# A change to a kernel

A Trainium2 kernel in Tile. Each change is traced through the code before it is run; then its result is given, and at the end why.

## The inputs

From the reference program:

~~~python
D_MODEL = 1024
BATCH = 1
SEQ = 1024
DEPTH = 1
RWKV_WIDTH = D_MODEL // 2
RWKV_HEAD = 64
RWKV_HEADS = RWKV_WIDTH // RWKV_HEAD
DECAY_RANK = 64
AAA_RANK = 64
GATE_RANK = 128
RWKV_SPLITS = (RWKV_WIDTH, 2 * RWKV_WIDTH, 3 * RWKV_WIDTH,
               3 * RWKV_WIDTH + DECAY_RANK, 3 * RWKV_WIDTH + DECAY_RANK + AAA_RANK)
N_RWKV_COLS = 3 * RWKV_WIDTH + DECAY_RANK + AAA_RANK + GATE_RANK
LNX_EPS = 64e-5
S5_WIDTH = D_MODEL // 2
S5_GROUP = 16
S5_GROUPS = S5_WIDTH // S5_GROUP
S5_STATE = 64
STEP_MIN = 1e-3
STEP_MAX = 1e-1
N_IN_COLS = N_RWKV_COLS + S5_WIDTH + 2 * D_MODEL
D_FF = 256 * ((8 * D_MODEL // 3 + 255) // 256)
CONV_WIDTH = 3
NORM_EPS = 1e-6
kernel_name = 'hybrid_rwkv7_s5_gated_merge_convffn'
~~~

The reference program's inputs, by name, type and shape:

~~~text
x: float32 [1, 1024, 1024]
norm_mix_pre: float32 [1, 1024]
norm_mix_post: float32 [1, 1024]
norm_ffn_pre: float32 [1, 1024]
norm_ffn_post: float32 [1, 1024]
w_in: float32 [1, 1024, 4352]
b_gate: float32 [1, 2048]
rwkv_shift_mu: float32 [1, 1792]
rwkv_w0: float32 [1, 512]
rwkv_w2: float32 [1, 64, 512]
rwkv_a0: float32 [1, 512]
rwkv_a2: float32 [1, 64, 512]
rwkv_g2: float32 [1, 128, 512]
rwkv_k_k: float32 [1, 512]
rwkv_k_a: float32 [1, 512]
rwkv_r_k: float32 [1, 8, 64]
rwkv_lnx_w: float32 [1, 512]
rwkv_lnx_b: float32 [1, 512]
s5_a_re: float32 [1, 32, 64]
s5_a_im: float32 [1, 32, 64]
s5_b_re: float32 [1, 32, 64, 16]
s5_b_im: float32 [1, 32, 64, 16]
s5_c_re: float32 [1, 32, 16, 64]
s5_c_im: float32 [1, 32, 16, 64]
s5_d: float32 [1, 512]
s5_log_step: float32 [1, 32]
s5_w_glu: float32 [1, 512, 512]
s5_b_glu: float32 [1, 512]
w_branch_rwkv: float32 [1, 512, 1024]
w_branch_s5: float32 [1, 512, 1024]
w_out: float32 [1, 1024, 1024]
ffn_w_up: float32 [1, 1024, 5632]
ffn_conv_w: float32 [1, 3, 5632]
ffn_conv_b: float32 [1, 5632]
ffn_w_down: float32 [1, 2816, 1024]
~~~

## The kernel

This version passes the check below. Parts that the changes do not touch are left out, as marked.

~~~python
import math
from contextlib import ExitStack
import numpy as np
import concourse.bass as bass
import concourse.tile as tile
from concourse import mybir
F32 = mybir.dt.float32
F32R = mybir.dt.float32r
I32 = mybir.dt.int32
AF = mybir.ActivationFunctionType
ALU = mybir.AluOpType
AX = mybir.AxisListType
PSUM = bass.MemoryType.PSUM
DRAM = bass.MemoryType.DRAM
D = 1024
T = 1024
NK = D // 128
# ... lines 18 to 25 left out
VEC = {}
_o = 0
for _n, _c in (("g_mix_pre", 8), ("g_mix_post", 8), ("g_ffn_pre", 8), ("g_ffn_post", 8),
# ... lines 29 to 31 left out
    VEC[_n] = (_o, _c)
    _o += _c
NVEC = _o
CST = {}
# ... lines 36 to 60 left out
class Kern:
# ... lines 62 to 69 left out
    def nm(self, s):
        self.n += 1
        return f"{s}_{self.n}"
# ... lines 73 to 90 left out
    def chk(self, bufs=2):
# ... lines 92 to 94 left out
    def vec(self, name, i):
        o, _ = VEC[name]
        return self.vecs[:, o + i:o + i + 1]
# ... lines 98 to 100 left out
    def rsqrt(self, x, n, tag):
# ... lines 102 to 108 left out
        for _ in range(3):
# ... lines 110 to 113 left out
    def load_w(self, *srcs):
        nc = self.nc
        wh, wl = [], []
        with self.tc.high_priority(HPW):
            for src in srcs:
                for o in range(0, src.shape[1], 512):
                    n = min(512, src.shape[1] - o)
                    h = self.wp.tile([128, 512], F32R, tag="wh", name=self.nm("wh"), bufs=NWH)
                    l = self.wp.tile([128, 512], F32R, tag="wl", name=self.nm("wl"), bufs=NWL)
                    f = self.wp.tile([128, 512], F32, tag="wf", name=self.nm("wf"), bufs=NWF)
                    nc.sync.dma_start(f[:, :n], src[:, o:o + n])
                    nc.scalar.copy(h[:, :n], f[:, :n])
                    nc.vector.tensor_tensor(l[:, :n], f[:, :n], h[:, :n].bitcast(F32), ALU.subtract)
                    wh.append(h)
                    wl.append(l)
        return wh, wl
    def mm3_steps(self, ps, w, wk, xh, xl, ks=None, first=True, last=True):
        wh, wl = w
        ks = list(ks or range(len(xh)))
        for k in ks:
# ... lines 134 to 139 left out
            mm(ps, a, xh[k], start=a0, stop=False)
            mm(ps, a, xl[k], start=False, stop=False)
            mm(ps, b, xh[k], start=False, stop=z0)
            yield 0.68
    def skewed(self, tiles, xs, ks, late):
        xh, xl = [x[0] for x in xs], [x[1] for x in xs]
        ps = [self.gmp() for _ in tiles]
        ks = list(ks)
        for p, (w, _) in zip(ps, tiles):
            yield from self.mm3_steps(p, w, 0, xh, xl, ks[:-late], last=False)
        for p, (w, use) in zip(ps, tiles):
            yield from self.mm3_steps(p, w, 0, xh, xl, ks[-late:], first=False)
            use(p)
    def mm3(self, *args):
        for _ in self.mm3_steps(*args):
            pass
    def drive(self, lanes):
        lanes = [[prio, gen, 0.0] for prio, gen in lanes]
        while lanes:
            for lane in lanes:
                prio, gen, ready = lane
                if self.fill and not self.pause and self.credit < 0:
                    continue
                if ready() if callable(ready) else ready <= self.now:
                    with self.tc.high_priority(prio):
# ... lines 165 to 177 left out
    def background(self):
        while self.fill and not self.pause:
            with self.tc.high_priority(self.fill_prio):
                c = next(self.fill[0], None)
# ... lines 182 to 185 left out
            self.fill.pop(0)
# ... lines 187 to 190 left out
    def split(self, hi, lo, x, eng=None):
        self.nc.scalar.copy(hi, x)
        (eng or self.nc.vector).tensor_tensor(lo, x, hi.bitcast(F32), ALU.subtract)
    def split_half(self, hi, lo, x, eng=None):
        self.nc.scalar.mul(hi, x, 0.5)
        self.nc.vector.scalar_tensor_tensor(lo, x, 0.5, hi.bitcast(F32), ALU.mult, ALU.subtract)
    def hsplit(self, x, k, hp, half=False, eng=None):
        hi = hp.tile([128, 512], F32R, tag=f"hh{k}", name=self.nm("hh"), bufs=1)
        lo = hp.tile([128, 512], F32R, tag=f"hl{k}", name=self.nm("hl"), bufs=1)
        (self.split_half if half else self.split)(hi, lo, x, eng or self.nc.vector)
        return hi, lo
    def sumsq(self, ss, sq, first):
        for tb in range(4):
            self.nc.tensor.matmul(ss[:, tb:tb + 1], sq[:, tb * 128:(tb + 1) * 128], self.ones1,
                                  start=first and tb == 0, stop=True, skip_group_check=True)
    def tm(self):
        return self.nrt.tile([128, 512], F32, tag="Tm", name=self.nm("tm"), bufs=NTM)
    def tx(self):
        return self.nrm.tile([128, 512], F32, tag="Tx", name=self.nm("tx"), bufs=NTX)
    def square_into(self, acc, x):
        sq = self.tm()
        self.nc.scalar.activation(sq, x, AF.Square)
        if acc is not None:
            self.nc.vector.tensor_tensor(sq, sq, acc, ALU.add)
        return sq
    def rstd(self, ss, eps, scale):
        v = self.small.tile([128, 4], F32, tag="rv", name=self.nm("rv"), bufs=2)
        self.nc.vector.tensor_scalar(v, ss[:, :4], scale, eps, ALU.mult, ALU.add)
        return self.rsqrt(v, 4, "nr")
    def spread(self, bc, y):
        for tb in range(4):
            self.nc.tensor.matmul(bc[:, tb * 128:(tb + 1) * 128], y[:, tb:tb + 1].to_broadcast([128, 128]),
                                  self.cst("ident"), start=tb == 0, stop=True, skip_group_check=True)
    def setup(self):
        nc = self.nc
# ... lines 226 to 232 stand in the diff
        self.edge = self.const.tile([128, 4 * FT], F32, name="edge")
        self.hpi = self.const.tile([128, 1], F32, name="hpi")
        nc.gpsimd.memset(self.hpi, math.pi / 2)
        o, n = VEC["mu"]
        self.mu1 = self.const.tile([128, n], F32, name="mu1")
        nc.vector.tensor_scalar(self.mu1, self.vecs[:, o:o + n], -1.0, 1.0, ALU.mult, ALU.add)
        self.hb = {}
        for name in ("b_gate", "w0", "a0", "b_glu"):
            o, n = VEC[name]
            t = self.const.tile([128, n], F32, name="hb_" + name)
            nc.vector.tensor_scalar(t, self.vecs[:, o:o + n], 0.5, None, ALU.mult)
            self.hb[name] = t
        o, n = VEC["k_a"]
        self.ka_h = self.const.tile([128, n], F32, name="ka_h")
        self.ka_1 = self.const.tile([128, n], F32, name="ka_1")
        nc.vector.tensor_scalar(self.ka_h, self.vecs[:, o:o + n], 0.5, None, ALU.mult)
        nc.vector.tensor_scalar(self.ka_1, self.vecs[:, o:o + n], -0.5, 1.0, ALU.mult, ALU.add)
    def s5_setup(self):
        nc, V = self.nc, self.nc.vector
        c = self.s5c
        a = self.a
        self.s5 = s = {}
        with self.tc.tile_pool(reuse_waits="tile", name="s5tmp", bufs=1) as pool:
            def sm(n=32, dt=F32):
                return pool.tile([128, n], dt, name=self.nm("sm"))
            lr, li, ls = sm(), sm(), sm()
            nc.scalar.dma_start(ls, a["s5_ls"])
            nc.scalar.dma_start(lr, a["s5_a"][0])
            nc.scalar.dma_start(li, a["s5_a"][1])
            def ts(x, s1, s2, o0, o1=None, out=None, n=32):
                y = out if out is not None else sm(n)
                if o1 is None:
# ... lines 265 to 279 left out
            def exp_parts(x):
# ... lines 281 to 288 left out
                k2 = tt(k, k1, ALU.subtract)
                out = []
                for kk in (k1, k2):
                    i = sm(dt=I32)
                    V.tensor_scalar(i, kk, 127.0, 2.0 ** 23, ALU.add, ALU.mult)
                    out.append(i.bitcast(F32))
# ... lines 295 to 313 left out
            rho = tt(rho1, t_, ALU.subtract)
            e = tt(rho1, rho, ALU.subtract)
            e = tt(e, t_, ALU.subtract)
# ... lines 317 to 319 left out
            def sincos(x):
# ... lines 321 to 324 left out
                nc.scalar.activation(co, ab, AF.Sin, bias=self.hpi, scale=-1.0)
# ... lines 326 to 328 left out
            xh = ts(rr, 0.5, None, ALU.mult)
            nc.scalar.activation(sh, xh, AF.Sin)
# ... lines 331 to 342 left out
            qi = tt(tt(u1, u2, ALU.subtract), rd, ALU.mult)
# ... lines 344 to 355 left out
            V.tensor_tensor(s["fl"], f, s["fh"], ALU.subtract)
# ... lines 357 to 360 left out
            wi = tt(u1, u2, ALU.subtract)
# ... lines 362 to 380 left out
            for w in (1, 2, 4):
# ... lines 382 to 388 left out
                V.tensor_tensor(ar[:, w + 1:2 * w + 1, :], t1, t2, ALU.subtract)
# ... lines 390 to 404 left out
    def s5_load(self, b):
        g8 = slice(b * 8, b * 8 + 8)
        self.s5w[b] = []
        for n, j in (("s5_b", 0), ("s5_b", 1), ("s5_c", 0), ("s5_c", 1)):
            t = self.s5c.tile([128, 8, 16], F32, tag=f"{n}{j}", name=self.nm(n), bufs=2)
            self.nc.sync.dma_start(t, self.a[n][j, :, g8, :])
            self.s5w[b].append(t)
    def s5_tables(self, b, d):
# ... lines 413 to 429 left out
        lin(bx, bre, bc_c(s["w4"]), bim, bc_c(s["w3"]), ALU.subtract, V)
# ... lines 431 to 448 left out
        V.tensor_tensor(cb[:, :, 1:9, :], cb[:, :, 1:9, :], ct2[:, :, 1:9, :], ALU.subtract)
        yield 0, T_TAB if b else T_TAB0
# ... lines 451 to 454 left out
        A.copy(wT[:, :, 0:2, :], ps.rearrange("p g (a n) -> p g a n", n=64))
# ... lines 456 to 462 left out
        A.copy(kpad[:, :, 7:15, :], ps[0:16].rearrange("p g (j c) -> p g j c", c=16))
        dg = self.s5p.tile([16, 8, 16], F32, tag="dg", name=self.nm("dg"))
        o, _ = CST["ident"]
# ... lines 466 to 477 left out
        V.tensor_tensor(ph, ph, cs, ALU.subtract)
# ... lines 479 to 481 left out
        V.tensor_tensor(ph, ph, cs, ALU.subtract)
        A.activation(cs, ph, AF.Abs)
        A.activation(sn, ph, AF.Sin, scale=SIN_SCALE)
        A.activation(cs, cs, AF.Sin, bias=self.hpi, scale=-SIN_SCALE)
        d.update(ca=ca, cb=cb, cs=cs, sn=sn, toep=toep, wT=wT)
        yield 1.8, T_TRIG
    def s5_batch(self, b, d, ys):
# ... lines 489 to 496 left out
        yield 0, T_US
        p1, p2 = (self.chk().rearrange("p (g n) -> p g n", n=128) for _ in range(2))
# ... lines 499 to 512 left out
        yield 3.6, T_SCAN
# ... lines 514 to 518 left out
        A.copy(y8, ps)
        for th in range(2):
# ... lines 521 to 527 left out
    def tg(self, tag, bufs, shape=(128, 512), dt=F32, pool=None):
# ... lines 529 to 539 left out
    def rwkv_front(self, d, u):
# ... lines 541 to 555 left out
        self.squared = A.activation(kk, k, AF.Square, scale=self.vec("k_k", p))
# ... lines 557 to 569 left out
        A.activation(pe[:, :, 1:65], c64(tz), AF.Exp, scale=-0.5 * CDEC)
        A.activation(tz, tz, AF.Exp, scale=0.5 * CDEC)
        G.tensor_copy(d["pt"][:, :, u], pe[:, :, 64])
        tk = self.tg("ld", NLD)
        A.activation(tk, ta, AF.Identity, bias=self.ka_1[:, p:p + 1], scale=self.ka_h[:, p:p + 1])
# ... lines 575 to 580 left out
        A.copy(c64(yb), y.unsqueeze(2).to_broadcast([128, 8, 64]))
        for tb in range(4):
            nc.tensor.transpose(kb[:, tb * 128:(tb + 1) * 128], yb[:, tb * 128:(tb + 1) * 128], self.cst("ident"))
        V.scalar_tensor_tensor(kk, k, self.vec("k_k", p), kb, ALU.mult, ALU.mult)
# ... lines 585 to 607 left out
        V.scalar_tensor_tensor(r, r, self.vec("r_k", p), tk, ALU.mult, ALU.mult)
# ... lines 609 to 614 left out
    def rwkv_nat(self, d):
# ... lines 616 to 621 left out
        for u in range(2):
            v = d["v"][u]
            for q in range(2):
# ... lines 625 to 627 left out
                A.copy(d["bkn"][:, u, 4 * q:4 * q + 4], ps)
# ... lines 629 to 637 left out
                for h in range(2):
                    A.copy(d["UV"][HS[1 - h], 4 * q:4 * q + 4, h, u], ps[HS[1 - h], :, HS[h]])
                yield 0.5, 0.8
    def rwkv_inv(self, d):
# ... lines 642 to 646 left out
        A.copy(x, self.cst("xinit").rearrange("p (s t) -> p s t", t=32).unsqueeze(1).to_broadcast([128, 2, 8, 32]))
# ... lines 648 to 665 left out
    def rwkv_level(self, d):
# ... lines 667 to 677 left out
        steps = ((lambda u, c, h: mm(p1[u][bot[h], c], gr[top[h], u, c, h, bot[h]], xz[top[h], u, c], start=c == 0, **kw),
                  lambda u, h: A.copy(xz[bot[h], u], p1[u][bot[h], 0:8])),
                 (lambda u, c, h: mm(p0[u][top[h], c], xz[bot[h], u, c], gr[bot[h], u, c, h, bot[h]], start=c == 0, **kw),
                  lambda u, h: A.copy(gr[top[h], u, :, h, bot[h]], p0[u][top[h], 0:8])))
# ... lines 682 to 691 left out
    def rwkv_chain(self, d):
# ... lines 693 to 701 left out
        def values(pg, c, u):
            for _, h, sl, ot in uh[0:2]:
                mm(pg[sl, u], gr[ot, u, c, h, sl], UV[ot, (c + h) % 8, h, u], start=u == 0, **kw)
        def keep(pg):
            t = self.small.tile([128, 2, 64], F32, tag="p1", name=self.nm("p1"), bufs=2)
            A.copy(t, pg)
            return t
        _, pg, _ = banks()
# ... lines 710 to 713 left out
        for c in range(8):
# ... lines 715 to 718 left out
            for u in range(2):
                for _, h, sl, ot in uh[0:2]:
# ... lines 721 to 735 left out
            A.copy(UV[64:128, (c + 1) % 8, 1], pu[64:128])
# ... lines 737 to 740 left out
            for h in range(2):
                A.copy(d["yn"][o:o + 64, c // 2, :, h], py[HS[1 - h]])
# ... lines 743 to 747 left out
    def urgent(self, gen):
        while True:
            with self.tc.high_priority(HPN - HP2):
# ... lines 751 to 754 left out
    def rwkv_out(self, d):
        th = d["th"]
# ... lines 757 to 760 left out
        def factors(u):
            r = []
            for src in (d["bv"][u], self.TG[2 * d["g"] + u][:, o]):
                t = self.tg("ld", NLD)
                (G if final else nc.sync).dma_start(t, src)
                r.append(t)
# ... lines 767 to 773 left out
        V.tensor_tensor(yn, yn, mean.unsqueeze(2).to_broadcast([128, 16, 64]), ALU.subtract)
        var = self.small.tile([128, 16], F32, tag="lv", name=self.nm("lv"), bufs=2)
        for j in range(2):
            sq = self.tg("ld", NLD, (128, 8, 64))
            A.activation(sq, yn[:, 8 * j:8 * j + 8], AF.Square)
            V.tensor_reduce(var[:, 8 * j:8 * j + 8], sq, AX.X, ALU.add)
        V.tensor_scalar(var, var, 1.0 / 64, 64e-5, ALU.mult, ALU.add)
        y = self.rsqrt(var, 16, "or")
        V.tensor_tensor(yn, yn, y.unsqueeze(2).to_broadcast([128, 16, 64]), ALU.mult)
        yield 0, T_LF if final else T_LN
        for u in range(2):
            p = 2 * d["g"] + u
            ps = self.rp((128, 4, 128))
            for c in range(4):
                nc.tensor.transpose(ps[:, c], d["yn"][:, c, u], self.cst("ident"))
            y1 = self.tg("ld", NLD)
            A.activation(y1, ps.rearrange("p c t -> p (c t)"), AF.Identity, bias=self.vec("lnx_b", p),
                         scale=self.vec("lnx_w", p))
            for t, op in zip(ts[u] if final else factors(u), (ALU.add, ALU.mult)):
                V.tensor_tensor(y1, y1, t, op)
            if final:
                self.br[p] = self.pair(1, p)
                self.split(*self.br[p], y1)
            elif d["g"]:
                self.kept.append(y1)
            else:
                nc.sync.dma_start(self.YR[p][:, o], y1)
            yield 0.5, 0
    def inproj(self, *jobs, between=None):
        ws = [self.load_w(self.a["w_in"][mt]) for mt, _ in jobs]
        for th in (1, 0) if between else (0, 1):
            for w, (_, use) in zip(ws, jobs):
                ps = self.gmp()
                yield from self.mm3_steps(ps, w, 0, [h[0] for h in self.h[th]], [h[1] for h in self.h[th]])
# ... lines 808 to 827 stand in the diff
        y = self.rstd(ss, 1e-6, 1.0 / D)
# ... lines 829 to 834 stand in the diff
            h.append(self.hsplit(xs[k], k, self.hp[th]))
        self.h[th] = h
    def shifted(self, ps, mt, th):
        V = self.nc.vector
        y = self.ev()
        mu = self.vec("mu", mt)
        self.nc.scalar.activation(y, ps, AF.Identity, scale=self.mu1[:, mt:mt + 1])
        V.scalar_tensor_tensor(y[:, 1:512], ps[:, 0:511], mu, y[:, 1:512], ALU.mult, ALU.add)
        if th == 0:
            V.tensor_copy(self.last[:, mt:mt + 1], ps[:, 511:512])
        else:
            V.scalar_tensor_tensor(y[:, 0:1], self.last[:, mt:mt + 1], mu, y[:, 0:1], ALU.mult, ALU.add)
        return y
    def shifted_into(self, xs, mt):
        nc = self.nc
        def use(th, ps):
            y = self.shifted(ps, mt, th)
            if mt == 12:
                nc.scalar.activation(y[0:64], y[0:64], AF.Tanh)
            else:
                nc.scalar.activation(y, y, AF.Tanh, scale=0.5)
                nc.gpsimd.tensor_scalar(y, y, 1.0, 0.5, ALU.add, ALU.mult)
            xs.append((self.lx(), self.lx()))
            self.split(*xs[-1], y)
        return use
    def lowrank(self, xs, js):
        nc = self.nc
        for j, hb, dst in js:
            w = self.load_w(self.a["w_lr"][j])
            for th in range(2):
                for p in range(4):
                    ps = self.gmp()
                    yield from self.mm3_steps(ps, w, p, [xs[th][0]], [xs[th][1]])
                    t = self.ev()
                    if hb is None:
                        nc.scalar.copy(t, ps)
                    else:
                        nc.scalar.activation(t, ps, AF.Tanh, bias=self.hb[hb][:, p:p + 1], scale=0.5)
                    if dst is self.TZ:
                        nc.gpsimd.tensor_scalar(t, t, 1.0, 1.0, ALU.add, ALU.mult)
                    nc.gpsimd.dma_start(dst[p][:, th * 512:th * 512 + 512], t)
    def rkv(self, p):
        for mt in (4 + p, p, 8 + p):
            def use(th, ps):
                y = self.shifted(ps, mt, th)
                self.nc.gpsimd.dma_start(self.RKV[mt][:, th * 512:th * 512 + 512], y)
            yield from self.inproj((mt, use))
    def mix_in(self):
        def mixed(a, b, n):
            for i, c in enumerate(a):
                yield c
                if i % n == n - 1:
                    c = next(b, None)
                    if c is not None:
                        yield c
            yield from b
        self.load_u8(self.stored)
        xs = [[], []]
        yield from self.inproj((12, self.shifted_into(xs[0], 12)))
        yield from mixed(self.rkv(0), self.lowrank(xs[0], ((0, "w0", self.TZ), (1, "a0", self.TA))), 3)
        yield from self.inproj((13, self.shifted_into(xs[1], 13)))
        yield from mixed(self.rkv(1), self.lowrank(xs[1], ((2, None, self.TG),)), 4)
        self.mixed_in = True
        for p in (2, 3):
            yield from self.rkv(p)
    def gate_tiles(self, *ms):
        def use(m, th, ps):
            t = self.ev()
            self.nc.scalar.activation(t, ps, AF.Tanh, bias=self.hb["b_gate"][:, m:m + 1], scale=0.5)
            self.nc.gpsimd.dma_start(self.GT[m][:, th * 512:th * 512 + 512], t)
        yield from self.inproj(*((18 + m, lambda th, ps, m=m: use(m, th, ps)) for m in ms),
                               between=self.merge_values if 15 in ms else None)
# ... lines 907 to 920 stand in the diff
    def start(self, xp):
        tc = self.tc
        def go(gen, n=1):
            for _ in range(n):
# ... lines 925 to 939 stand in the diff
            self.nc.sync.dma_start(self.csts[:, 128:NCST], self.a["cst"][:, 128:NCST])
# ... lines 941 to 965 stand in the diff
        self.stored = 3
    def pair(self, where, k):
        hp = self.hp[where]
        return tuple(hp.tile([128, 512], F32R, tag=f"{n}{k}", name=self.nm(n), bufs=1) for n in ("hh", "hl"))
    def lx(self):
        return self.lxp.tile([128, 512], F32R, tag="lx", name=self.nm("lx"))
    def s5_y(self, t, b, th):
        self.nc.gpsimd.dma_start(t, self.YU[b][th].rearrange("c g j n -> (c g) j n"))
        y = self.nc.scalar.activation(t, t, AF.Gelu_apprx_tanh)
        if self.squared is not None:
            self.tc.add_manual_dep(y.ins, self.squared.ins.name, ORDER)
        return t.rearrange("p j n -> p n j")
    def s5_split(self, hi, lo, y):
        r = [x.rearrange("p (n j) -> p n j", j=8) for x in (hi, lo)]
        self.nc.scalar.copy(r[0], y)
        self.nc.vector.tensor_tensor(r[1], y, r[0].bitcast(F32), ALU.subtract)
    def glu_tile(self, m, xs, t, y, to, ahead=False):
        nc = self.nc
        w = self.load_w(self.a["w_glu"][m])
        if ahead:
            y = lambda v=y(): v
        ps = self.gmp()
        yield from self.mm3_steps(ps, w, 0, [x[0] for x in xs], [x[1] for x in xs])
        t3 = t.rearrange("p (n j) -> p n j", j=8)
        nc.scalar.activation(t, ps, AF.Tanh, bias=self.hb["b_glu"][:, m:m + 1], scale=0.5)
        nc.vector.scalar_tensor_tensor(t3, t3, 1.0, y(), ALU.add, ALU.mult)
        self.split_half(*to, t)
    def gate(self, j, m, th, br, t, out):
        nc = self.nc
        w = self.load_w(self.a["w_br"][j, m])
        (nc.gpsimd if th else nc.sync).dma_start(t, self.GT[8 * j + m][:, th * 512:th * 512 + 512])
        ps = self.gmp()
        yield from self.mm3_steps(ps, w, 0, [b[0] for b in br], [b[1] for b in br])
# ... lines 999 to 1003 left out
    def value(self, k, th):
        hh, hl = self.pair(1, k)
# ... lines 1006 to 1008 left out
    def merge_values(self):
        if not self.xs0:
            for b in range(4):
                y = self.hp[1].tile([128, 8, 64], F32, tag=f"hh{b}", name=self.nm("y"), bufs=1)
                y = self.s5_y(y, b, 0)
                self.xs0.append(self.pair(1, 4 + b))
# ... lines 1015 to 1017 left out
        for k in range(2):
            self.br0.append(self.value(k, 0))
        for k, y in enumerate(self.kept):
            self.br0.append(self.pair(1, 2 + k))
            self.split(*self.br0[-1], y)
    def merge(self, mg):
# ... lines 1024 to 1026 left out
        br, xs = self.br0, self.xs0
        yield 0
        first = []
        for i in range(NK + MGAP):
            if i < NK:
                first.append(self.hp[0].tile([128, 512], F32, tag=f"h{'lh'[i // 4]}{i % 4}", name=self.nm("hl"), bufs=1))
                yield from self.gate(0, i, 0, br[0:4], first[i], first[i])
            if MGAP <= i < MGAP + 4:
                m = i - MGAP
                br.append(self.pair(0, 4 + m))
                yield from self.glu_tile(m, xs, self.ev(), lambda: self.s5_y(self.ev(s8), m, 0), br[4 + m])
        for m in range(NK):
            mg.append(self.pair(1, (m + 4) % NK))
# ... lines 1040 to 1044 left out
    def s5_inputs(self, xs):
        s8 = (128, 8, 64)
        for b in range(4):
            y = self.s5_y(self.et(s8), b, 1)
            xs.append(self.slots("ex", b))
            self.s5_split(*xs[b], y)
    def s5_glu(self):
        s8, xs = (128, 8, 64), []
        self.br5 = [None] * 4
        def tile(m):
            self.br5[m] = self.slots("eb", m)
            yield from self.glu_tile(m, xs, self.et(), lambda: self.s5_y(self.et(s8), m, 1), self.br5[m], True)
        self.s5_inputs(xs)
        return [tile(m) for m in range(4)]
    def out_glu(self, mg):
        for m in range(NK):
            yield from self.outproj_tile(0, m, mg, self.mx0)
            for _ in range(2):
                if self.glu and m >= 4 and self.now >= self.glu_ready:
                    yield from self.glu.pop(0)
    def merge_s5(self, first):
        while self.glu:
            yield from self.glu.pop(0)
        for m in range(NK):
# ... lines 1069 to 1073 left out
            first.append(self.early.tile([128, 512], F32, tag=f"ex{m}", name=self.nm("e"), bufs=1))
# ... lines 1075 to 1080 left out
    def merge_rk(self, first, mg):
# ... lines 1082 to 1084 left out
        for m in range(NK):
            mg.append(self.slots("eb", m) if m < 4 else [self.t2(F32R), self.t2(F32R)])
            yield from self.merged_sum(0, m, 1, self.br, first[m], self.t2(), mg[m])
        self.merged = True
    def post_norm(self, src, y, th, gain, resid, store, squares=None):
        nc = self.nc
        o = slice(th * 512, th * 512 + 512)
        xs, sq = [], []
        def load(k):
            if k < NK:
                xs.append(self.tx())
# ... lines 1096 to 1098 left out
        bc = self.rp()
        self.spread(bc, y)
        yield 0.9, 0
        for k in range(NK):
            y = src[k]
            nc.vector.scalar_tensor_tensor(y, y, self.vec(gain, k), bc, ALU.mult, ALU.mult)
            (nc.vector if k % 2 or squares is not None else nc.gpsimd).tensor_tensor(y, y, xs[k], ALU.add)
            load(k + NTX)
            if squares is not None:
                sq.append(self.square_into(sq[-1] if sq and th == 0 else None, y))
# ... lines 1109 to 1111 left out
        if squares is not None:
            yield 0, T_N2 if th else T_N5
            for i, x in enumerate(sq if th else sq[-1:]):
                self.sumsq(squares, x, i == 0)
                yield 0.5, T_N4
    def outproj_tile(self, th, m, mg, mx):
        w = self.load_w(self.a["w_out"][m])
        ps = self.gmp()
        yield from self.mm3_steps(ps, w, 0, [x[0] for x in mg], [x[1] for x in mg])
        self.outproj_end(th, m, mx, ps)
    def outproj_end(self, th, m, mx, ps):
        nc, hp = self.nc, self.hp[th]
        y = hp.tile([128, 512], F32, tag=f"hl{m}", name=self.nm("mx"), bufs=1)
        nc.scalar.copy(y, ps)
        mx.append(y)
        sq = hp.tile([128, 512], F32, tag=f"hh{m}", name=self.nm("sq"), bufs=1)
        nc.scalar.activation(sq, y, AF.Square)
        if m:
            nc.vector.tensor_tensor(sq, sq, self.acc[th], ALU.add)
        self.acc[th] = sq
    def outproj(self, th, mg, mx):
        yield from self.skewed([(self.load_w(self.a["w_out"][m]), lambda ps, m=m: self.outproj_end(th, m, mx, ps))
                                for m in range(2)], mg, range(NK), 2)
        for m in range(2, NK):
            yield from self.outproj_tile(th, m, mg, mx)
    def mid_norms(self, th, mx):
# ... lines 1138 to 1154 left out
        bc = self.rp()
        self.spread(bc, y)
        yield 0.9, T_N1
        self.h[th] = [None] * NK
        for k in KORD:
# ... lines 1160 to 1163 left out
            nc.vector.scalar_tensor_tensor(y, mx[k], self.vec("g_ffn_pre", k), bc, ALU.mult, ALU.mult)
# ... lines 1165 to 1168 left out
    def prep_t(self):
        V, q = self.nc.vector, self.nc.sync
        def keep(n, j, x):
            hi, lo = [self.topp.tile([128, 512], F32R, tag=f"{c}{n}{j}", name=self.nm("t"), bufs=1) for c in "hl"]
            self.split(hi, lo, x)
            self.T[n].append((hi, lo))
        for j in range(4):
# ... lines 1176 to 1178 left out
            V.tensor_tensor(x, b12, b11, ALU.subtract)
            keep(0, j, x)
            V.tensor_tensor(b12, b22, b12, ALU.subtract)
            V.tensor_tensor(b22, b22, x, ALU.subtract)
            keep(1, j, b22)
        for j in range(4):
# ... lines 1185 to 1187 left out
            V.tensor_tensor(b21, b21, self.y1[4 + j], ALU.subtract)
            keep(3, j, b21)
    def ahead(self):
        for i in range(NFIRST + 2, FT):
            w = self.load_w(self.a["w_up"][i][:, 512:1024])
# ... lines 1193 to 1195 left out
            self.nc.scalar.copy(t, ps)
            self.nc.gpsimd.dma_start(self.AH[i], t)
    def conv1(self, ps, i, th):
# ... lines 1199 to 1201 left out
        nc.scalar.activation(y, ps, AF.Identity, bias=self.vec("cb", i), scale=self.vec("cw2", i))
        if th == 0:
            nc.vector.tensor_copy(e, ps[:, 510:512])
        for lag, nme in ((1, "cw1"), (2, "cw0")):
            w = self.vec(nme, i)
# ... lines 1207 to 1210 left out
    def up1_steps(self, i, th):
        w = self.load_w(self.a["w_up"][i])
        ps = self.gmp()
        yield from self.mm3_steps(ps, w, 0, [h[0] for h in self.h[th]], [h[1] for h in self.h[th]])
        return self.conv1(ps, i, th)
    def up1_pair(self, i, th):
        y = []
        yield from self.skewed([(self.load_w(self.a["w_up"][j]), lambda ps, j=j: y.append(self.conv1(ps, j, th)))
# ... lines 1219 to 1234 left out
    def fast_weights(self, i, a1):
        nc, V, hp = self.nc, self.nc.vector, self.hp[1]
        L, R = slice(0, 512), slice(512, 1024)
        def pair(n):
            return [self.upt(f"{c}{n}", F32R) for c in "hl"]
# ... lines 1240 to 1245 left out
        if a1 is None:
            a1 = {1: (two(r1[:, L], [x[:, L] for x in pair(0)]), 0)}
        V.tensor_tensor(s[:, L], r2[:, L], r2[:, R], ALU.add)
        V.tensor_tensor(s[:, R], s[:, L], r1[:, L], ALU.subtract)
        s12 = two(s, pair(1))
        V.tensor_tensor(r2[:, L], r1[:, L], r2[:, L], ALU.subtract)
        s3 = two(r2, pair(2))
        V.tensor_tensor(r1[:, R], r1[:, R], s[:, R], ALU.subtract)
# ... lines 1254 to 1256 left out
    def product(self, ps, w, xs, first):
        (wh, wl), o = w
        mm = self.nc.tensor.matmul
        for k, (xh, xl) in enumerate(xs):
            c = slice(o + k * 128, o + k * 128 + 128)
            mm(ps, wh[:, c], xh, start=first and k == 0, stop=False, skip_group_check=True)
            mm(ps, wh[:, c], xl, start=False, stop=False, skip_group_check=True)
            mm(ps, wl[:, c], xh, start=False, stop=k == 3, skip_group_check=True)
    def fast_up(self, begun):
        nc, V, A = self.nc, self.nc.vector, self.nc.scalar
        b22 = self.h[1][4:8]
        xs = {3: b22, 4: self.T[3], 5: self.T[0], 6: self.T[1], 7: self.T[2]}
        def keep(n, i, ps):
            t = self.hp[1].tile([128, 512], F32, tag=f"h{'hl'[i % 2]}{n}", name=self.nm("p"), bufs=1)
            A.copy(t, ps)
            return t
        def conv2(z, i):
            y = self.upt("y", bufs=3)
            A.activation(y, z, AF.Identity, bias=self.vec("cb", i), scale=self.vec("cw2", i))
            for lag, nme in ((1, "cw1"), (2, "cw0")):
                V.scalar_tensor_tensor(y[:, lag:], z[:, 0:1024 - lag], self.vec(nme, i), y[:, lag:], ALU.mult, ALU.add)
            return y
        def finish(d):
            i = d["i"]
            self.product(d["b"], d["w"][4], xs[4], False)
            A.copy(d["val"][:, 0:512], d["b"])
# ... lines 1283 to 1329 left out
    def down(self, dq0, dqf, dqt, dqa, dqs, dqb):
# ... lines 1331 to 1351 left out
        cA, cT, cS, cB = [[None] * ng for _ in range(4)]
# ... lines 1353 to 1365 left out
        def sub(o, x, y):
            V.tensor_tensor(o, x, y, ALU.subtract)
# ... lines 1368 to 1400 left out
        def step(op, q, m, ps, start, stop):
            (wh, wl), (xh, xl) = op
            c, x = slice(q * 512 + m * 128, q * 512 + m * 128 + 128), slice(q * 512, q * 512 + 512)
            mm(ps, wh[:, c], xh[:, x], start=start, stop=False, skip_group_check=True)
            mm(ps, wh[:, c], xl[:, x], start=False, stop=False, skip_group_check=True)
            mm(ps, wl[:, c], xh[:, x], start=False, stop=stop, skip_group_check=True)
# ... lines 1407 to 1422 left out
        def squares(th, x):
            sq = dqa.tile([128, 512], F32, tag="sq", name=self.nm("sq"), bufs=4)
            A.activation(sq, x, AF.Square)
            if acc[th] is not None:
                add(sq, sq, acc[th])
            acc[th] = sq
        def resid(th):
            xs = []
            for m in range(0, NK, 2):
                t = cache("T" if th == 0 else "A", (0, 1, 3, 4)[m // 2])
                for q in range(2):
                    x = t[:, q * 512:q * 512 + 512]
                    nc.sync.dma_start(x, self.X1[(m + q) * 128:(m + q) * 128 + 128, th * 512:th * 512 + 512])
                    xs.append(x)
            return xs
        def outputs(th, src, bc, xs):
            for m in OUTORD[th]:
                y = stage(0)[:, 0:512]
                V.scalar_tensor_tensor(y, src[m], self.vec("g_ffn_post", m), bc, ALU.mult, ALU.mult)
# ... lines 1442 to 1444 left out
        f = [[None] * NK for _ in range(2)]
        b, x = [bank(m) for m in range(4)], [bank(4 + m) for m in range(4)]
        def keep1(m):
            f[0][m] = ft(f"p{m}")
            A.copy(f[0][m], b[m])
# ... lines 1450 to 1452 left out
        def keep2(m):
            f[1][m] = ft(f"q{m}")
            A.copy(f[1][m], b[m])
        def c22(m):
            y = f[1][4 + m] = ft(f"r{m}")
            A.copy(y, b[m])
            add(y, y, x[m])
        def c21(m):
            y = f[0][4 + m] = ft(f"s{m}")
            A.copy(y, b[m])
            squares(0, y)
            squares(1, f[1][4 + m])
        def c12(m):
# ... lines 1466 to 1468 left out
            else:
                last.append(acc[1])
                acc[1] = None
                squares(1, f[1][m])
        def middle(g):
# ... lines 1474 to 1478 left out
            elif g == 1:
                bc = bank(1)
                self.spread(bc, d["y"])
                d["bc"] = dq0.tile([128, 512], F32, tag="bc", name=self.nm("bc"), bufs=1)
                A.copy(d["bc"], bc)
            elif g == 3:
                outputs(0, f[0], d["bc"], d["xs"])
# ... lines 1486 to 1498 left out
        bc = bank(3)
        self.spread(bc, y)
        outputs(1, f[1], bc, d["xs1"])
    def build(self):
        tc, nc = self.tc, self.nc
        with tc.tile_pool(reuse_waits="tile", name="const", bufs=1) as self.const, tc.tile_pool(reuse_waits="tile", name="small", bufs=1) as self.small, \
# ... lines 1505 to 1515 left out
            self.H0 = [dr(f"H0{k}", (128, 512)) for k in range(NK)]
# ... lines 1517 to 1520 left out
            with tc.manual_schedule(engines={mybir.EngineType.PE}), \
                    tc.tile_pool(reuse_waits="tile", name="pad", bufs=1, side="right") as pad:
                self.nc.gpsimd.memset(pad.tile([128, 40], F32, name="pad"), 0.0)
                with tc.tile_pool(reuse_waits="tile", name="hp0", bufs=1, side="right") as hp0, \
                        tc.tile_pool(reuse_waits="tile", name="hp1", bufs=1, side="right") as hp1, ExitStack() as tops:
                    self.hp = (hp0, hp1)
                    with ExitStack() as low:
# ... lines 1528 to 1537 left out
                        self.early_stack.close()
                        self.topp = tops.enter_context(tc.tile_pool(reuse_waits="tile", name="topp", bufs=1, side="right"))
                        self.work = low.enter_context(tc.tile_pool(reuse_waits="tile", name="work3", bufs=NT2C))
                        self.y1, self.T = [None] * NK, [[] for _ in range(4)]
                        self.fill, self.fill_prio = [self.first_units(0), self.ahead()], 0
                        self.drive([(HP2, self.mid_norms(1, mx))])
                        self.prep_t()
                        self.fill.append(self.first_units(1))
                        self.drain()
                        begun = {}
                        for i in (NFIRST, NFIRST + 1):
                            wh, wl = self.load_w(self.a["w_up"][i])
                            begun[i] = self.begin(i, {n + 1: ((wh[n], wl[n]), 0) for n in range(2)})
                    with tc.tile_pool(reuse_waits="tile", name="upz", bufs=1) as upz, tc.tile_pool(reuse_waits="tile", name="ups", bufs=1) as ups, \
                            tc.tile_pool(reuse_waits="tile", name="upr", bufs=1) as upr, tc.tile_pool(reuse_waits="tile", name="upy", bufs=1) as upy:
                        self.up = dict(zg=upz, zv=upz, h0=upz, s=ups, h1=ups, l1=ups, h2=ups, l2=ups, r1=upr, r2=upr,
                                       l0=upr, y=upy)
                        self.fast_up(begun)
                with ExitStack() as st:
                    def pool(n, **k):
                        return st.enter_context(tc.tile_pool(reuse_waits="tile", name=n, bufs=1, **k))
                    right = [pool(n, side="right") for n in ("dq0", "dqf", "dqt")]
                    left = [pool(n) for n in ("dqa", "dqs", "dqb")]
                    self.ps = pool("psw", space=PSUM)
                    self.down(*right, *left)
    def mix_out(self, mx):
        mg = []
        merge = self.merge_rk(self.first, mg)
        with self.tc.high_priority(HPW):
            next(merge)
        self.fill += [merge, self.outproj(1, mg, mx)]
        self.drive([(HP2, self.mid_norms(0, self.mx0))])
# ... lines 1570 to 1576 stand in the diff
        self.opened, self.outs, self.br0, self.xs0, self.kept, self.y0, self.merged, self.levelled = False, 0, [], [], [], None, False, None
        self.squared = None
        self.s5_in_done, self.stored, self.mixed_in, self.open = -1, None, False, 0
        with tc.tile_pool(reuse_waits="tile", name="lxp", bufs=4) as self.lxp, tc.tile_pool(reuse_waits="tile", name="s5c", bufs=1) as self.s5c, \
                tc.tile_pool(reuse_waits="tile", name="u8p", bufs=1) as u8p, tc.tile_pool(reuse_waits="tile", name="eva", bufs=NEVA) as self.evp, \
                tc.tile_pool(reuse_waits="tile", name="psx", bufs=1, space=PSUM) as self.psx:
            self.ps, self.ngm = self.psx, 4
# ... lines 1584 to 1590 stand in the diff
                self.tabs = self.s5_done = -1
                self.drive([(HP, self.s5_lane()), (HP, self.tab_lane())])
                self.drain(lambda: self.mixed_in and not self.open)
        self.early_stack = ExitStack()
        self.rka = self.early_stack.enter_context(tc.tile_pool(reuse_waits="tile", name="rka", bufs=1, side="right"))
        with tc.tile_pool(reuse_waits="tile", name="rk", bufs=1) as self.rk, tc.tile_pool(reuse_waits="tile", name="evb", bufs=NEV) as self.evp, \
                tc.tile_pool(reuse_waits="tile", name="psy", bufs=1, space=PSUM) as self.psx:
            self.ps, self.ngm = self.psx, 2
            self.rwkv_setup()
            self.ds = [{} for _ in range(4)]
            self.nat = self.prep = -1
            self.leveling, self.masked = False, 0.0
            self.fronts = 0
            mg, self.mx0 = [], []
            self.drive([(HP2, self.chain_lane(mg)), (HP, self.prep_lane(0)), (HP, self.prep_lane(1)),
                        (0, self.glu_lane())])
            self.drain(lambda: self.mark)
    def s5_lane(self):
        for b in range(4):
            yield 0, lambda: self.s5_in_done >= b and self.tabs >= b
            yield from self.s5_batch(b, self.s5d[b], self.YU[b])
            self.s5_done = b
    def tab_lane(self):
        for b in range(4):
            yield 0, lambda: self.s5_done >= b - 2
            yield from self.s5_tables(b, self.s5d[b])
            if b < 2:
                self.s5_load(b + 2)
            self.tabs = b
    def prep_lane(self, u):
        for i, d in enumerate(self.ds):
            yield 0, lambda: self.nat >= i - 1
# ... lines 1623 to 1626 left out
            if u:
                yield 0, lambda: self.fronts == 2 * i + 2
                with self.tc.high_priority(HPW):
                    self.rwkv_inv(d)
                self.inverse, self.prep = self.now + T_INV, i
    def glu_lane(self):
        yield 0, lambda: self.opened
        self.glu = self.s5_glu()
        self.glu_ready = self.now + T_GLU
    def chain_lane(self, mg):
        out = None
        for i, d in enumerate(self.ds):
            yield 0, lambda: self.prep >= i
            yield from self.rwkv_nat(d)
            self.nat = i
            ready = self.inverse
            if out:
                yield from out
                self.outs = i
            if i == 2:
                self.fill += [self.merge(mg), self.out_glu(mg)]
            if i == 3:
                self.early_stack.close()
                self.early = self.early_stack.enter_context(self.tc.tile_pool(reuse_waits="tile", name="early", bufs=1, side="right"))
                self.first, self.br = [], [None] * 4
                self.opened = True
                self.fill.append(self.merge_s5(self.first))
            yield 0, max(ready - self.now, 0)
            self.leveling = True
            yield from self.rwkv_level(d)
            self.leveling = False
            yield from self.rwkv_chain(d)
            if i == 3:
                self.pause, self.chained = False, True
            out = self.rwkv_out(d)
            if i < 3:
# ... lines 1663 to 1669 stand in the diff
T_X, T_GLU = 3.0, 25.0
T_N0, T_RS, T_N1, T_N2, T_N4, T_N5, T_N3 = 2.5, 4.0, 2.2, 5.0, 1.6, 24.0, 2.0
NET = 5
T_PN = 8.0
KORD = (0, 4, 1, 5, 2, 6, 3, 7)
MGAP = 3
PACE, CREDIT = 0.8, 2.0
NLD = 10
NWH = 4
NWL = 4
NWF = 2
NEV = 3
NFIRST = 1
DGROUPS = ((0, 1), (2, 3), (10,), (4, 5), (6, 7), (8, 9))
OUTORD = ((0, 1, 2, 3, 4, 5, 6, 7), (4, 5, 6, 7, 0, 1, 2, 3))
NT2C = 7
NSET = 3
NSB = 2
NT4 = 8
NG = 12
ADDV = (1, 3, 5, 7)
ACCV = (1, 3, 5, 6, 7)
MIDP = 150
HPW, HPS, HPF, HPN = 400000, 450000, 470000, 500000
ORDER = mybir.DependencyInfo(mybir.DependencyClass.NoSync, mybir.DependencyReason.SCHED_ONLY)
HP, HP2 = 100000, 200000
NT2B = 15
NTX = 6
NTM = 4
_INS = ("x", "w_in", "vec", "cst", "w_lr", "w_glu", "w_br", "w_out", "w_up", "w_down",
        "s5_a", "s5_ls", "s5_b", "s5_c", "s5_d")
def _layout(i):
# ... lines 1702 to 1704 left out
    q = np.arange(f["w_in"].shape[1])
    q[14 * 128:18 * 128] = 14 * 128 + p
    f["w_in"] = f["w_in"][:, q]
# ... lines 1708 to 1712 left out
    vec = {"g_mix_pre": f["norm_mix_pre"], "g_mix_post": f["norm_mix_post"], "g_ffn_pre": f["norm_ffn_pre"],
# ... lines 1714 to 1717 left out
    vec = np.concatenate([vec[n].reshape(-1, 128).T for n in VEC], axis=1)
# ... lines 1719 to 1722 left out
    return {
        "x": np.ascontiguousarray(f["x"].T), "w_in": tiles(f["w_in"]), "vec": np.ascontiguousarray(vec),
# ... lines 1725 to 1748 left out
~~~

## The check

Each version is built for the chip and then run in the instruction-level simulator with its race detector on. The run must end, and the outputs must be finite and agree with the reference within bounds. A version can fail by a data race, a semaphore race, a deadlock, NaN or inf, wrong values, a read of memory that it has not written, or a refusal by the build. The simulator fills memory that was never written with NaN and refuses most reads of bytes that still belong to an earlier tile. Tile gives a tile its slot at its first write; tiles of one tag take their slots in the order in which the code first writes them, while other ready work may be reordered; a deadlock over slots is found when the kernel is built. The race detector takes semaphore waits and drains, with what follows from them, as order. Queue order serves between TensorE's matmuls and transposes, except in the row-tile case below; on another engine it does not order a compute instruction's write after an earlier compute instruction's read, whatever the distance. It also counts as data races, when nothing orders them, two engines on one PSUM bank and 32-partition quadrant, reads included; two matmuls from different row tiles of one tiling mode into one bank and quadrant; and two Pool instructions in which different Q7 cores both read or both write the same 16 partitions, the cores being counted from each operand's start partition. A wait on an engine's compute instruction covers its earlier compute instructions. Most reads of SBUF or PSUM bytes last written under another tensor's name are refused, padding included.

## Change 1, to the kernel above

~~~diff
--- before.py
+++ after.py
@@ -226,7 +226,11 @@
         self.vecs = self.const.tile([128, NVEC], F32, name="vecs")
         self.csts = self.const.tile([128, NCST], F32, name="csts")
         nc.gpsimd.dma_start(self.csts[:, 0:128], self.a["cst"][:, 0:128])
-        nc.gpsimd.dma_start(self.vecs, self.a["vec"])
+        o, n = VEC["g_mix_pre"]
+        nc.scalar.dma_start(self.vecs[:, o:o + n], self.a["vec"][:, o:o + n])
+        for x, y in ((0, o), (o + n, NVEC)):
+            if y > x:
+                nc.gpsimd.dma_start(self.vecs[:, x:y], self.a["vec"][:, x:y])
         self.ones1 = self.const.tile([128, 1], F32, name="ones1")
         nc.gpsimd.memset(self.ones1, 1.0)
         self.last = self.const.tile([128, 14], F32, name="last")
@@ -808,20 +812,26 @@
                 use(th, ps)
             if between and th:
                 between()
-    def load_x(self, th, pool):
-        xs = []
-        for k in range(NK):
+    def load_x(self, th, pool, xs, n):
+        for k in range(len(xs), n):
             x = pool.tile([128, 512], F32, name=self.nm("x"), tag="x", bufs=16)
             self.nc.sync.dma_start(x, self.a["x"][k * 128:k * 128 + 128, th * 512:th * 512 + 512])
             xs.append(x)
-        return xs
     def norm(self, th, xs, pool):
         nc = self.nc
+        if th == 0:
+            self.raw += [self.pair(1, k) for k in range(NK)]
+        yield
         ss = self.chk()[:, 0:512]
         for k in range(0, NK, 2):
             sq = [pool.tile([128, 512], F32, tag="sq", name=self.nm("sq"), bufs=8) for _ in range(2)]
             for i in range(2):
-                nc.scalar.activation(sq[i], xs[k + i], AF.Square)
+                x, g = xs[k + i], self.vec("g_mix_pre", k + i)
+                if th == 0:
+                    hi, lo = self.raw[k + i]
+                    nc.scalar.activation(hi, x, AF.Identity, scale=g)
+                    nc.vector.scalar_tensor_tensor(lo, x, g, hi.bitcast(F32), ALU.mult, ALU.subtract)
+                nc.scalar.activation(sq[i], x, AF.Square)
             nc.vector.tensor_tensor(sq[0], sq[0], sq[1], ALU.add)
             self.sumsq(ss, sq[0], k == 0)
             yield
@@ -829,6 +839,10 @@
         yield
         bc = self.chk()[:, 0:512]
         self.spread(bc, y)
+        if th == 0:
+            self.rbc = pool.tile([128, 512], F32, tag="rbc", name=self.nm("rbc"))
+            nc.scalar.copy(self.rbc, bc)
+            yield
         h = []
         for k in range(NK):
             nc.vector.scalar_tensor_tensor(xs[k], xs[k], self.vec("g_mix_pre", k), bc, ALU.mult, ALU.mult)
@@ -907,14 +921,19 @@
     def load_u8(self, b):
         self.nc.sync.dma_start(self.u8[b], self.US[b].rearrange("i c g n -> (i c) g n"))
         self.s5_in_done = b
-    def s5_in(self, bs, th, ws):
-        xh, xl = [h[0] for h in self.h[th]], [h[1] for h in self.h[th]]
+    def s5_in(self, bs, th, ws, raw=False):
+        h = self.raw if raw else self.h[th]
+        xh, xl = [x[0] for x in h], [x[1] for x in h]
         ps = [self.gmp() for _ in bs]
         for _ in zip(*(self.mm3_steps(p, w, 0, xh, xl) for p, w in zip(ps, ws))):
             yield 1.36
         for b, p in zip(bs, ps):
             y = self.ev((128, 8, 64))
-            self.nc.scalar.copy(y.rearrange("p i n -> p n i"), p.rearrange("p (n j) -> p n j", j=8)[:, :, ::-1])
+            t, p = [x.rearrange("p (n j) -> p n j", j=8) for x in (self.rbc, p)]
+            if raw:
+                self.nc.vector.tensor_tensor(y.rearrange("p i n -> p n i"), p[:, :, ::-1], t[:, :, ::-1], ALU.mult)
+            else:
+                self.nc.scalar.copy(y.rearrange("p i n -> p n i"), p[:, :, ::-1])
             self.nc.sync.dma_start(self.US[b].rearrange("i c g n -> (c g) i n")[:, :, th * 64:th * 64 + 64], y)
     def s5_ws(self, bs):
         return [self.load_w(self.a["w_in"][14 + b]) for b in bs]
@@ -925,15 +944,31 @@
                 with tc.high_priority(HPN if gen in norms else HPW):
                     next(gen, None)
         with tc.high_priority(HPN):
-            xs = [self.load_x(0, xp)]
             self.setup()
+            ws, xs = [[None] * 2, [None] * 2], [[], []]
+            def half_w(o):
+                for i in range(2):
+                    with tc.high_priority(HPN - HPW):
+                        w = self.load_w(self.a["w_in"][16 + i][:, o:o + 512])
+                    ws[0][i] = [a + b for a, b in zip(ws[0][i], w)] if o else w
+            half_w(0)
+            self.load_x(0, xp, xs[0], 6)
+            half_w(512)
+            self.load_x(0, xp, xs[0], 8)
             norms = [self.norm(0, xs[0], xp)]
+        go(norms[0])
+        a = self.s5_in((2, 3), 0, ws[0], True)
+        for k in range(4):
+            go(norms[0])
+            go(a, 2)
         with tc.high_priority(HPF - HPW):
-            ws = [self.s5_ws((2, 3))]
-        go(norms[0], 6)
+            ws[1] = self.s5_ws((0, 1))
+        go(norms[0])
+        b = self.s5_in((0, 1), 0, ws[1], True)
         with tc.high_priority(HPW):
-            xs.append(self.load_x(1, xp))
+            self.load_x(1, xp, xs[1], 8)
             norms.append(self.norm(1, xs[1], xp))
+        go(norms[1])
         with tc.high_priority(HPS):
             self.s5_setup()
         with tc.high_priority(HP):
@@ -941,25 +976,26 @@
             self.s5w = {}
             self.s5_load(0)
             self.s5_load(1)
-        a = self.s5_in((2, 3), 0, ws[0])
-        go(a, 8)
-        with tc.high_priority(HPW):
-            ws.append(self.s5_ws((0, 1)))
-        go(a)
-        b = self.s5_in((0, 1), 0, ws[1])
-        go(b)
-        for _ in range(4):
+        go(b, 3)
+        go(norms[0])
+        with tc.high_priority(HPN - HPW):
+            go(a)
+        go(norms[0])
+        for _ in range(5):
             go(norms[1])
             go(b)
-        go(norms[1])
-        go(b, 1)
-        go(norms[1])
-        go(b, 3)
-        c = self.s5_in((0, 1), 1, ws[1])
-        go(c, 9)
+        with tc.high_priority(HPN - HPW):
+            go(b)
+        g = self.gate_tiles(0, 1)
+        go(g, 8)
+        go(norms[1], 2)
+        go(g, 8)
+        self.started = g
+    def s5_rest(self):
+        yield from self.s5_in((0, 1), 1, self.s5_ws((0, 1)))
+        yield 0
         for b in range(2):
             self.load_u8(b)
-    def s5_rest(self):
         yield from self.s5_in((2, 3), 1, self.s5_ws((2, 3)))
         yield 0
         self.load_u8(2)
@@ -1570,7 +1606,7 @@
         self.drain()
     def front_half(self):
         tc = self.tc
-        self.h = [None, None]
+        self.h, self.raw = [None, None], []
         self.now = self.credit = 0.0
         self.pause, self.fill_prio, self.acc = False, HPW, {}
         self.mark, self.chained, self.glu, self.glu_ready = False, False, [], 0.0
@@ -1584,7 +1620,7 @@
             self.u8 = [u8p.tile([128, 8, 128], F32, name=f"u8_{b}") for b in range(4)]
             with tc.tile_pool(reuse_waits="tile", name="xp", bufs=1) as xp:
                 self.start(xp)
-                self.fill = [self.s5_rest(), self.mix_in()] + [self.gate_tiles(m) for m in range(14)] + [
+                self.fill = [self.started, self.s5_rest(), self.mix_in()] + [self.gate_tiles(m) for m in range(2, 14)] + [
                     self.gate_tiles(14, 15)]
             with tc.tile_pool(reuse_waits="tile", name="s5p", bufs=1) as self.s5p:
                 self.s5d = [{} for _ in range(4)]
@@ -1663,7 +1699,7 @@
                 r = next(out)
             else:
                 yield from self.urgent(out)
-T_US, T_TAB0, T_TAB, T_TRIG, T_SCAN = 5.0, 18.0, 20.0, 12.0, 13.0
+T_US, T_TAB0, T_TAB, T_TRIG, T_SCAN = 5.0, 30.0, 20.0, 12.0, 13.0
 T_LD, T_LT = 14.0, 3.0
 NEVA = 4
 T_KN, T_BK, T_GR, T_INV, T_LV, T_CH, T_LN, T_LF = 17.0, 13.0, 2.5, 62.0, 1.0, 0.8, 16.0, 14.5
~~~

### Trace

1. Hunks, in order.
   - setup: `vecs` is loaded by two or three DMAs (scalar queue for the `g_mix_pre` columns, gpsimd for the rest).
   - `load_x` becomes resumable over tag `x` (bufs 16).
   - `norm`: for th 0 it takes eight `self.pair(1, k)` (hp1 tags `hh{k}`, `hl{k}`), has a new first yield, writes hi/lo of x·g, and fills `rbc` (one 2 KiB slot in xp) from PSUM.
   - `s5_in`: gains `raw`, and multiplies the PSUM result by `rbc`.
   - `start`: reordered; weights come in halves, and gate tiles 0 and 1 begin early.
   - `s5_rest`: takes over groups (0,1) for th 1.
   - `front_half`: initialises `raw`, and `fill` begins with `started`. `T_TAB0` becomes 30.

2. vecs. `VEC` starts at `_o = 0` with `("g_mix_pre", 8)`, so o=0, n=8. The pair (0,0) is skipped and (8,NVEC) is loaded. Columns 0..7 and 8..NVEC-1 cover the tile once. Every later `vecs` read is an ordinary tile read, so both DMAs are waited on where their columns are read. Closed.

3. Weights. `half_w(0)` loads `w_in[16]` and `w_in[17]` columns 0..511, one `wh` and one `wl` each. `half_w(512)` appends the second: `[a + b for a, b in zip(ws[0][i], w)]` gives [[wh0,wh1],[wl0,wl1]], which `wh, wl = w` unpacks. This is the list that one `load_w` over 1024 columns returns. Groups (2,3) were `w_in[14+2]` and `w_in[14+3]`, so the indices match. Four `wh` and four `wl` tiles fill NWH=4 and NWL=4. The third `wf` (NWF=2) waits for a scalar copy and a vector subtract that need only the first DMA. Closed.

4. Generator counts. norm 0: call 1 takes the pairs; calls 2 to 5 do k=0,2,4,6; call 6 does `rstd`; call 7 does the spread and `rbc`; call 8 does the hsplits and sets `self.h[0]`. norm 1: call 1 does nothing, 2 to 5 the squares, 6 `rstd`, 7 the spread, hsplits and end. Each `s5_in` has 8 yields, and the ninth call evicts.

5. Does `a` read a raw tile before its write? First trip: norm call 2 writes raw[0] and raw[1], then `go(a, 2)` does k=0 and k=1. Third trip: call 4 writes raw[4] and raw[5], then k=4,5. Last: call 5 writes 6 and 7, then k=6,7. `self.raw` already has eight entries from call 1, before `a` builds `xh`. The writers are `activation(hi, x, Identity, scale=g)` and the vector subtract into `lo`, both full width. Closed.

6. Does `a` evict before `rbc` exists? `go(a)` for the ninth call follows `go(norms[0])` call 7, which runs `nc.scalar.copy(self.rbc, bc)`. `b` does 3 steps before call 7 and 5 in the loop of five, making 8; its ninth call comes after the loop. Both evictions have `rbc` written under its own name. Closed.

7. Is the arithmetic equal? h = x·g·rstd, with rstd per token, and tokens are columns of the matmul output. Wᵀ(x·g) times `rbc` column by column is the same value. Both `t` and `p` are viewed as "p n j" and reversed in j, so token n·8+j meets its own rstd. `y` is viewed as [128,64,8] as well. The tensor_tensor has one PSUM input and one SBUF input; the Trainium skill's PSUM page allows VectorE one tensor input from PSUM. Closed.

8. `bc` is read by ScalarE into `rbc` and by VectorE in the hsplit products, on one bank. The PSUM page makes two engines on one bank a collision, reads included. Both accesses are to one PSUM tile, and Tile serialises same-bank pairs of two engines within a tensor. No private synchronisation is involved. Closed.

9. PSUM slots. `a` takes two gmp banks and `b` the next two, with ngm=4. Gate 0 takes a fifth and waits for `a`'s eviction, which is traced earlier; gate 1 waits likewise; gate th 1 waits for `b`'s eviction, also earlier. `chk` with bufs=2: ss0, bc0, ss1, bc1. ss1 needs the read by rstd 0 (call 6), traced before norm 1 call 2. bc1 needs the readers of bc0, ending at norm 0 call 8, before norm 1 call 7. PE order is fixed by the manual schedule, and each wait points to earlier PE work. No cycle appears.

10. hp1 slots. norm 1's hsplit reuses `hh{k}` and `hl{k}` with bufs=1, so it waits for the raw tiles' last readers, `b`'s k=0..7 matmuls. Those are all traced before `go(norms[1], 2)`. In PE order, between them stand norm 1's sums, gate 0 on `self.h[0]` and the spread, none of which needs `self.h[1]`. Is `self.h[1]` needed too early? `go(g, 8)` twice covers jobs 0 and 1 on th 0; th 1 begins on call 17, from `fill`. Closed.

11. Weight slots. `ws[1]` needs `a`'s weights, whose eight steps are traced before it. The gate's four tiles need `b`'s, traced before `g` starts. `s5_rest` loads after `started` has finished in `fill`. Eva tiles (4): two for `a`, two for `b`; gate 0's reuses `a`'s first, after its US store. x: 8+8 tiles in 16 slots. sq: norm 1's eight reuse norm 0's, whose reads precede. Closed.

12. With `raw=False`, `self.rbc.rearrange` is evaluated in `s5_rest`, after xp has closed. Is that a read of freed bytes? `t` is used only in the raw branch, so no instruction touches it; only a view is formed. Whether forming a view on a closed pool's tile is objected to is not shown by any printed line. `rbc` is read by engines only inside `start`, while xp is open.

13. US and u8. `s5_rest` stores th 1 of (0,1), then `load_u8(0)` and `load_u8(1)`; th 0 came from `b`. (2,3) then follows, with `load_u8(2)` and `stored = 3`, before `mix_in` runs `load_u8(self.stored)`, because `fill` is sequential. `s5_lane` waits on `self.s5_in_done >= b`, which now rises inside `fill`. b=2 and 3 already depended on `fill` that way, and T_TAB0=30 gives the time. The body of `drive` that calls `background` is left out. DRAM tile order is tracked.

14. Gates. `gate_tiles(0, 1)` makes two jobs whose lambdas bind `m=m`; `range(2, 14)` and (14,15) complete the sixteen. `started` is set before `fill` reads it.

15. Space: `rbc` adds 2 KiB per partition to xp; the total cannot be formed from the printed lines.

16. No fault was found. The riskiest new access is the reuse of hp1 for the raw tiles under norm 1's hsplits. It is closed by `go(b)` being traced to its last step before `go(norms[1], 2)`. Residual doubt lies in the view on the closed xp tile and the unseen space total. The forecast is a pass.

Verdict before the run: it passes the check (chance of passing: 80 in 100).

### Result

The version passed the check.

## Why change 1 passed

A near version deadlocked:

~~~text
DeadlockException: Deadlock detected!
Tile s5_b_339_1457 (needed by I-1458, InstDMACopy from kernel.py::414) is waiting for a slot of tag 's5_b0' of pool 's5c' (bufs=2); all of that tag's slots are held by s5_b_183_712, s5_b_187_720.
Tile s5_b_340_1459 (needed by I-1460, InstDMACopy from kernel.py::414) is waiting for a slot of tag 's5_b1' of pool 's5c' (bufs=2); all of that tag's slots are held by s5_b_184_714, s5_b_188_722.
Tile wf_235_903 (needed by I-904, InstDMACopy from kernel.py::124) is waiting for a slot of tag 'wf' of pool 'wp' (bufs=2); all of that tag's slots are held by wf_229_891, wf_232_897.
[cut]
~~~

From that version to this one:

~~~diff
--- before.py
+++ after.py
@@ -991,10 +991,10 @@
         go(norms[1], 2)
         go(g, 8)
-        c = self.s5_in((0, 1), 1, ws[1])
-        go(c, 9)
         self.started = g
+    def s5_rest(self):
+        yield from self.s5_in((0, 1), 1, self.s5_ws((0, 1)))
+        yield 0
         for b in range(2):
             self.load_u8(b)
-    def s5_rest(self):
         yield from self.s5_in((2, 3), 1, self.s5_ws((2, 3)))
         yield 0
~~~

The riskiest place is the four `wh` and four `wl` slots (NWH = 4, NWL = 4). `ws[1]` fills them with four tiles each; the gate's `load_w` calls, two jobs of 1024 columns, need four each again. TensorE order is the written order under `manual_schedule`, so every reader of `ws[1]` must stand before the gate's matmuls. Here `b` is the last reader, ending before `g = self.gate_tiles(0, 1)`. Groups (0, 1) of th 1 reload their weights: `yield from self.s5_in((0, 1), 1, self.s5_ws((0, 1)))`, run from `fill` after `self.started`.

The near version wrote `c = self.s5_in((0, 1), 1, ws[1])` and `go(c, 9)` after the 16 gate steps. Those steps wait for weight tiles, the tiles wait for `ws[1]` to be released, and its release waits for `c`, which is queued behind them. The message shows `wf_235_903` waiting for slots held by `wf_229_891` and `wf_232_897`. Likely those two wait for the scalar copy or subtract into a `wh` or `wl` tile that cannot get a slot; no printed line names that tag, and the message is cut. The `s5_b0` and `s5_b1` lines are likely downstream. The slot rule comes from the check and the code. Nothing of that version reached a chip.

The trace in hindsight. The forecast was right. Step 11 decided it: "The gate's four tiles need `b`'s, traced before `g` starts", with `s5_rest` loading only after `started`. It states the order without noting that one later reader of `ws[1]` would close a cycle.

Step 10 is false in "between them stand norm 1's sums": the last sum (k=6) is norm 1 call 5, in trip 4 of the loop of five, while `b`'s k=7 comes in trip 5. Only gate 0 and the spread stand between; the conclusion holds.

The pass settles the doubts of step 12 (a view formed on the closed `rbc` tile) and step 15 (space) for the build and simulator. Step 13 rested partly on the left-out body of `drive`.

To carry over. When TensorE's order is the written order under `manual_schedule` and work that loads weights is moved ahead of another user of tiles already loaded, count the tag's slots and check that the old tiles' last TensorE reader precedes the first matmul needing the new ones; if not, reloading them is one cure.
